# A change to a kernel

A Trainium2 kernel in raw Bass. Each change is traced through the code before it is run; then its result is given, and at the end why.

## The inputs

From the reference program:

~~~python
D_MODEL = 1024
BATCH = 1
SEQ = 256
DEPTH = 2
HEAD_DIM = 64
N_RET = 6
N_NSA = 6
N_KV = 2
HPG = N_NSA // N_KV
N_GM = 4
GM_DIM = 64
RET_W = N_RET * HEAD_DIM
NSA_W = N_NSA * HEAD_DIM
GM_W = N_GM * GM_DIM
MIX_W = RET_W + NSA_W + GM_W
RET_CHUNK = 128
CMP_LEN = 32
CMP_STRIDE = 16
SEL_BLOCK = 64
N_SEL = 16
WINDOW = 512
Q_BLOCK = 128
GM_CHUNK = 128
N_BUCKETS = 32
MAX_DISTANCE = 128
ROPE_THETA = 10000.0
D_FF = -(-8 * D_MODEL // (3 * 256)) * 256
SPLIT_SIZES = (RET_W, RET_W, RET_W, RET_W, NSA_W, 3 * 2 * N_KV * HEAD_DIM, 3 * N_NSA, 2 * GM_W)
IN_W = sum(SPLIT_SIZES)
EPS = 1e-6
BIG = 1e9
NEG = -1e30
DEPTH_2 = 1
D_MIX = D_MODEL
GLA_WIDTH = D_MIX // 2
S5_WIDTH = D_MIX - GLA_WIDTH
GLA_HEADS = 4
GLA_DV = GLA_WIDTH // GLA_HEADS
GLA_DK = GLA_DV // 2
GLA_LOWRANK = 16
GLA_TAU = 16.0
GLA_CHUNK = 64
S5_CH = 16
S5_GROUPS = S5_WIDTH // S5_CH
S5_STATE = 64
DT_MIN = 1e-3
DT_MAX = 1e-1
N_EXPERTS = 32
TOP_K = 4
D_FF_2 = D_MODEL
SWIGLU_ALPHA = 1.702
SWIGLU_LIMIT = 7.0
def setup_inputs(seed=0):
    out = dict(first_inputs(seed))
    for name, value in second_inputs(seed + 1).items():
        if name != "x":
            out[name + "_2"] = value
    return out
def setup_inputs(seed=0):
    import zlib
    import numpy as np
    out = dict(_drawn_inputs(seed))
    spreads = {}
    factors = {'nsa_q_gain': 8.0,
     'nsa_k_gain': 8.0,
     'gm_b': 3.543,
     'mix_post_g_2': 3.163,
     'ffn_post_g_2': 4.708,
     'b_alpha_2': 2.954,
     'gla_norm_g_2': 3.2,
     's5_lambda_re_2': 200.0,
     's5_lambda_im_2': 2.74,
     's5_log_dt_2': 2.872,
     's5_b_re_2': 13.504,
     's5_b_im_2': 10.036,
     's5_c_re_2': 3.508,
     's5_c_im_2': 3.536,
     's5_glu_b_2': 8.0,
     'router_b_2': 4.303,
     'exp_b_gu_2': 8.0,
     'exp_b_down_2': 8.0}
    for name, (base, spread) in spreads.items():
        noise = np.random.default_rng([zlib.crc32(name.encode()), seed]).standard_normal(out[name].shape)
        drawn = base * np.exp(spread * noise) if base else spread * noise
        out[name] = __import__('jax').numpy.asarray(drawn.astype(out[name].dtype))
    for name, factor in factors.items():
        out[name] = (out[name] * factor).astype(out[name].dtype)
    return out
~~~

## The kernel

This version passes the check below. Parts that the changes do not touch are left out, as marked.

~~~python
from contextlib import ExitStack
import numpy as np
import concourse.bass as bass
from concourse import mybir
F32 = mybir.dt.float32
I32 = mybir.dt.int32
U32 = mybir.dt.uint32
ALU = mybir.AluOpType
ACT = mybir.ActivationFunctionType
AX_X = mybir.AxisListType.X
P = 128
T, TT = 256, 2
D, KC = 1024, 8
# ... lines 14 to 35 left out
PC_N = 568 + 128
K_ID, K_GAIN, K_FLIP, K_COS, K_SIN, K_DEC, K_TRI = 0, 128, 136, 264, 328, 392, 392 + 6 * 256
K_CM = K_TRI + 128
K_SUT, K_ONE, K_IOTA, K_E32, K_RST, K_SEL, K_GM = (K_CM + 32 + i for i in (0, 128, 256, 384, 416, 672, 800))
K_I32 = K_GM + 128
K_BDK, K_BDV = K_I32 + 32, K_I32 + 38
K_EM = K_BDV + 6
K_ALL = K_EM + 128
N_EXPERTS = 32
SWIGLU_ALPHA, SWIGLU_LIMIT = 1.702, 7.0
TWO_PI = 6.283185307179586
TWO_PI_HI = 6.28125
ROUND = 1.5 * 2 ** 23
Q_MPRE, Q_FPRE, Q_ADB, Q_BAL, Q_LRE, Q_LIM, Q_LDT, Q_D, Q_GLB, Q_WA, Q_WL, Q_RW, Q_C, Q_RB, Q_BD = (
# ... lines 50 to 59 stand in the diff
    k[:, K_ID:K_ID + P] = np.eye(P)
    k[:, K_FLIP:K_FLIP + P] = np.eye(P)[::-1]
# ... lines 62 to 64 left out
    k[:, K_COS:K_COS + 64] = np.cos(ang).reshape(P, 64)
    k[:, K_SIN:K_SIN + 64] = np.sin(ang).reshape(P, 64)
    t = np.arange(T)
    for h in range(NH):
        lg = np.log(1.0 - 2.0 ** (-5.0 - h))
        d = t[None, :] - p[:, None]
        k[:, K_DEC + h * T:K_DEC + (h + 1) * T] = np.where(d >= 0, np.exp(np.maximum(d, 0) * lg), 0.0) * HD ** -0.5
    k[:, K_TRI:K_TRI + P] = p[None, :] >= p[:, None]
    end = 16 * np.arange(NCMP) + 31
    k[:, K_CM:K_CM + 30] = ((np.arange(TT)[None, :, None] * P + p[:, None, None]) >= end).reshape(P, 30)
    k[:, K_SUT:K_SUT + P] = p[:, None] < p[None, :]
    k[:, K_ONE:K_ONE + P] = 1.0
    k[:, K_IOTA:K_IOTA + P] = p % 64
    k[:, K_E32:K_E32 + 32] = np.arange(32)
    k[:, K_RST:K_RST + T] = t % 64 != 0
    k[:, K_SEL:K_SEL + P] = (p % 32 == 0)[:, None]
# ... lines 81 to 87 stand in the diff
    k = np.zeros((WIN_BUCKETS, 1024), np.float32)
    dist = 255 - np.arange(511)
# ... lines 90 to 96 left out
class Link:
# ... lines 98 to 103 left out
    def to(self, ins, sem, value):
        ins.then_inc(sem, 1)
        self.eng.wait_ge(sem, value)
# ... lines 107 to 122 left out
SLOTS, SLOT_TURNS = 10, 5
# ... lines 124 to 155 left out
def counts_before(steps):
    at, out = 0, {}
# ... lines 158 to 161 left out
PE2 = counts_before([("n_t", 2), ("al_p", 1), ("al_m", 1), ("ke_p", 1), ("sc_p", 1), ("dl_p", 1), ("o_p", 1), ("ot_p", 1), ("gl_p", 1),
# ... lines 163 to 166 left out
DVE2 = counts_before([("u_ang", 1), ("u_cs", 1), ("u_cm", 1), ("x_add_0", 1), ("n_y_0", 1), ("x_add_1", 1), ("n_xn_1", 1),
    ("n_hd_1", 4), ("u_ed", 1), ("al_d", 1), ("al_b", 1), ("al_q", 1), ("sc_d", 2), ("st_d", 1), ("go_d", 2), ("s5_d", 1), ("w_x2_0", 2), ("w_x2_1", 2), ("w_h1", 1),
    ("m_ch", 1), ("m_top", 1), ("m_gd", 1), ("m_cnt", 1), ("m_tab", 1), ("r_done", 2)])
def program(nc, a, out, scratch):
    ctx = ExitStack()
    with ctx:
# ... lines 173 to 187 left out
        par = sb("par", [P, PC_N])
        bm = sb("bm", [P, NH, T])
        K = sb("K", [P, K_ALL])
        tmp = sb("tmp", [P, 1536])
        st = sb("st", [P, 256])
# ... lines 193 to 198 left out
        PS = ctx.enter_context(nc.psum_tensor("PS", [P, 8, 512], F32))
        mix = xn
        hTf = hT[:, :, :].rearrange("p k t -> p (k t)")
        ws = ring[:, 4:6, :].rearrange("p s n -> p (s n)")
        mixT = ws[:, 0:2048].rearrange("p (k t) -> p k t", k=KC)
        S = [ws[:, 2048 + 384 * i:2432 + 384 * i] for i in range(4)]
# ... lines 205 to 213 left out
        tbf = tb[:, :, :, :].rearrange("p a b c -> p (a b c)")
        ident = K[:, K_ID:K_ID + P]
# ... lines 216 to 226 left out
        p2 = pf[:, 4096:4096 + Q_N]
        g_ffn = K[:, K_DEC:K_DEC + 1024]
# ... lines 229 to 241 left out
        macc = [tmp[:, 512 + 512 * i:1024 + 512 * i] for i in range(2)]
        vv2 = tmp[:, 0:1024].rearrange("p (t c) -> p t c", t=TT)
        blf = late[:, 13 * T:13 * T + 4 * NCMP * 16]
        cs, mc, s5v, ph = blf[:, 0:8], blf[:, 900:932], blf[:, 300:492], blf[:, 500:516]
        paux = par[:, 0:512]
        og, sgate = xn[:, :, 0:512], xn[:, :, 512:1024]
        sct = [half.rearrange("p (c t) -> p c t", c=4) for half in (par[:, 0:512], pf[:, Q_N + 4096:Q_N + 4608])]
        osq = hTf[:, 1024:2048]
# ... lines 250 to 252 left out
        zt = [K[:, K_DEC:K_DEC + 1024].rearrange("p (a n) -> p a n", a=2), xn[:, :, 512:1024]]
        yq = tTf[:, 1024:2048]
        dtile = [t.rearrange("p (a n) -> p a n", a=2) if len(t.shape) == 2 else t for t in (bmf[:, 0:1024], xn[:, :, 0:512], xn[:, :, 0:512], ssm[:, 0:2, :])]
# ... lines 256 to 270 stand in the diff
        shift_f, gain_f = mc[:, 16:24], mc[:, 24:32]
        mix_i = bmf[:, 416:432].bitcast(U32)
        item_i = bmf[:, 432:544].bitcast(I32)
        def slot_of(r, s):
            at = (6 * r + s) % SLOTS
# ... lines 276 to 282 stand in the diff
            s_ek s_gt s_gh s_sc s_sd s_ex s_sw s_tp s_pt s_pv s_t0 s_e3 s_c1 s_c2 s_c3 s_c4 s_c5 s_c6 s_bv s_c7 s_c8 s_c9 s_c10 s_c11
# ... lines 284 to 290 stand in the diff
        freed = [sem(f"freed{i}") for i in range(RING)]
        block = ctx.enter_context(nc.Block())
        def source(key, l):
# ... lines 294 to 303 left out
            return a["w_down"][l, :, 4 * n * D:(4 * n + m) * D], m * D
# ... lines 305 to 308 left out
        def _(sp):
            sp.dma_start(x[:, 0, :], a["x"][0, 0:P, :]).then_inc(g.s_id, 16)
            for n, (key, l) in enumerate(LOADS):
                if key[0] == "params":
                    sp.wait_ge(g.s_wo, TT * DEPTH)
                    sp.dma_start(p2, a["params_2"]).then_inc(g.r_par, 16)
                    sp.dma_start(ssm.rearrange("p i n -> p (i n)"), a["ssm_matrices"]).then_inc(g.r_ssm, 16)
                    sp.dma_start(g_row, a["ada_b_gates"].broadcast_to([P, 2048])).then_inc(g.r_row, 16)
                    sp.dma_start(post, a["post_gains"].broadcast_to([P, 2048])).then_inc(g.r_row, 16)
# ... lines 318 to 330 left out
                if n == LAYER_RING - 1:
                    sp.wait_ge(g.s_b0, 1)
                    sp.dma_start(scratch, brow).then_inc(g.s_b1, 16)
                    sp.dma_start(K[:, K_FLIP:K_ALL], a["constants"][:, K_FLIP:K_ALL]).then_inc(g.s_k, 16)
# ... lines 335 to 338 left out
            for s in FIRST_ORDER:
                sp.wait_ge(freed[s], USES_BEFORE[s] + 1)
                sp.dma_start(slot_of(0, s), a["exp_w"][0, s]).then_inc(landed[s], 16)
            sp.wait_ge(landed[3], 16 * LOADS_BEFORE[3] + 16)
            sp.dma_start(slot_of(1, 3), a["exp_w"][1, 3]).then_inc(landed[3], 16)
            sp.wait_ge(g.pe2, PE2["gl_p"] + 1)
            sp.wait_ge(landed[0], 16 * LOADS_BEFORE[0] + 16)
            sp.dma_start(slot_of(1, 0), a["exp_w"][1, 0]).then_inc(landed[0], 16)
            sp.wait_ge(g.dve2, DVE2["s5_d"] + 1)
            sp.wait_ge(landed[2], 16 * LOADS_BEFORE[2] + 16)
            sp.dma_start(slot_of(1, 2), a["exp_w"][1, 2]).then_inc(landed[2], 16)
            sp.wait_ge(g.pe2, PE2["m_bd"] + 1)
            sp.wait_ge(g.u_pa, 7)
            sp.wait_ge(g.dve2, DVE2["m_cnt"] + 1)
            sp.wait_ge(landed[1], 16 * LOADS_BEFORE[1] + 16)
            sp.dma_start(slot_of(1, 1), a["exp_w"][1, 1]).then_inc(landed[1], 16)
# ... lines 355 to 357 left out
            for e in range(1, N_EXPERTS):
                before, done = done, items_until(e - 1)
                for s in range(4 if e == 1 else 0, RING):
# ... lines 361 to 363 left out
                    sp.dma_start(slot_of(e % SLOT_TURNS, s), a["exp_w"][e, s]).then_inc(landed[s], 16)
            for t in range(TT):
                sp.wait_ge(g.dve2, DVE2["r_done"] + t + 1)
# ... lines 367 to 369 left out
        def _(act):
            link = Link(act, g.s_act)
            act.dma_start(K[:, 0:K_FLIP], a["constants"][:, 0:K_FLIP]).then_inc(g.s_id, 16)
# ... lines 373 to 381 left out
            for l in range(DEPTH):
                def turned(done, n, t, gain):
                    for c in range(4, 8):
                        ins = nc.scalar.activation(hT[:, c, P * t:P * t + P], PS[:, 5 + 2 * t, P * (c - 4):P * (c - 4) + P], ACT.Copy,
                                                   scale=gain[:, c:c + 1])
# ... lines 387 to 394 left out
                for t in range(TT):
                    act.wait_ge(g.s_xt, TT * l + t + 1)
                    turned(g.s_ha, TT * l, t, (K[:, K_GAIN:K_GAIN + 8], par[:, PC_ATTN:PC_ATTN + 8])[l])
                    if l == 0 and t == 0:
                        act.dma_start(par[:], a["layer_params"][0]).then_inc(g.s_par, 16)
# ... lines 400 to 407 left out
                def keys_turned(br, bank):
                    for gr in range(2):
                        for h2 in range(2):
                            rows = slice(64 * gr, 64 * gr + 64)
                            ins = nc.scalar.activation(tT[64 * h2:64 * h2 + 64, 9 + 2 * br + gr, :], PS[rows, bank, 0:256], ACT.Copy,
                                                       scale=par[rows, PC_KG + 1 + br:PC_KG + 2 + br])
# ... lines 414 to 417 left out
                def exps(p):
                    for i in range(2):
# ... lines 420 to 422 left out
                        link(nc.scalar.activation(s[:, 0:256], s[:, 0:256], ACT.Exp, scale=-1.0, bias=st[:, 64 + 2 * c + 1:64 + 2 * c + 2],
                                                  accum_out=st[:, 96 + 2 * c + 1:96 + 2 * c + 2]))
                        link.to(nc.scalar.activation(s[:, 256:384], s[:, 256:384], ACT.Exp, scale=-1.0, bias=st[:, 64 + 2 * c:64 + 2 * c + 1],
                                                     accum_out=st[:, 96 + 2 * c:96 + 2 * c + 1]), g.s_ex, l * 12 + c + 1)
# ... lines 427 to 489 left out
                if l + 1 < DEPTH:
                    act.dma_start(par[:], a["layer_params"][l + 1]).then_inc(g.s_par, 16)
# ... lines 492 to 520 left out
            def shifted(c, t, bank, col):
                return nc.scalar.activation(hT[:, c, P * t:P * t + P], PS[:, bank, P * (c % 4):P * (c % 4) + P], ACT.Identity,
                                            bias=mc[:, col + c:col + c + 1], scale=mc[:, col + 8 + c:col + 9 + c])
            act.wait_ge(g.pe2, PE2["n_t"] + 1)
# ... lines 525 to 531 left out
            act.wait_ge(g.pe2, PE2["n_t"] + 2)
# ... lines 533 to 543 left out
            act.wait_ge(g.pe2, PE2["al_p"] + 1)
            copied(alr, PS[0:16, 5, 0:256], g.act2, ACT2["al_e"] + 1)
            act.wait_ge(g.pe2, PE2["al_m"] + 1)
# ... lines 547 to 581 left out
            act.wait_ge(g.pe2, PE2["ke_p"] + 1)
            copied(ke.rearrange("p t c -> p (t c)"), PS[:, 0, :], g.act2, ACT2["ke_e"] + 1)
            def gelu_tanh(q0, q1, value):
                act.wait_ge(g.y_g1, value)
# ... lines 586 to 591 left out
            act.wait_ge(g.pe2, PE2["o_p"] + 1)
# ... lines 593 to 597 left out
            act.wait_ge(g.pe2, PE2["ot_p"] + 1)
            link.to(nc.scalar.activation(hT[:, 0:4, :].rearrange("p (b c) t -> p b (c t)", b=2), PS[:, 6:8, :], ACT.Copy, scale=p2[:, Q_GG:Q_GG + 1]),
                    g.act2, ACT2["ot_e"] + 1)
            act.wait_ge(g.pe2, PE2["gl_p"] + 1)
            for q in range(4):
                link.to(nc.scalar.activation(yw[:, 256 * q:256 * q + 256], PS[:, q // 2, 256 * (q % 2):256 * (q % 2) + 256], ACT.Tanh,
                                             scale=0.25, bias=s5v[:, GLB][:, q:q + 1]), g.act2, ACT2["gl_s"] + q + 1)
            act.wait_ge(g.dve2, DVE2["s5_d"] + 1)
            for q in range(4):
                act.dma_start(bgu[32 * q:32 * q + 32, :], a["exp_b_gu"][:, 512 * q:512 * q + 512]).then_inc(g.m_bg, 16)
            def mixed_squares(t, nh):
                act.wait_ge(g.pe2, PE2["w_o"] + 2 * t + nh + 1)
# ... lines 610 to 625 left out
            act.wait_ge(g.pe2, PE2["w_t0"] + 1)
            copied(hT[:, :, 0:P], PS[:, 6:8, :].rearrange("p b (c n) -> p (b c) n", c=4), g.act2, ACT2["w_h0"] + 1)
            act.wait_ge(g.pe2, PE2["w_lc"] + 1)
            copied(lrow, PS[:, 0, 0:32], g.act2, ACT2["w_lc"] + 1)
            act.wait_ge(g.pe2, PE2["w_lr0"] + 1)
            copied(lgT[:, 0, :], PS[:, 2, 0:P], g.act2, ACT2["w_l0"] + 1)
            residual_squares(1)
            act.wait_ge(g.pe2, PE2["w_t1"] + 2)
            copied(hT[:, 4:8, P:2 * P], PS[:, 1, :].rearrange("p (c n) -> p c n", c=4), g.act2, ACT2["w_h1"] + 1)
            act.wait_ge(g.pe2, PE2["w_lr1"] + 1)
            copied(lgT[:, 1, :], PS[:, 3, 0:P], g.act2, ACT2["w_l1"] + 1)
# ... lines 637 to 643 stand in the diff
            items = act.value_load(item_i[0:1, ENDS_AT + 31:ENDS_AT + 32], min_val=N_EXPERTS, max_val=MAX_ITEMS)
            with act.Fori(0, items) as n:
# ... lines 646 to 661 stand in the diff
            def rsqrt(src, n, parts=P, dst=None):
                y, q = st[0:parts, 160:160 + n] if dst is None else dst, st[0:parts, 184:184 + n]
                link(v.tensor_scalar(sti[0:parts, 0:n], src.bitcast(I32), 1, None, ALU.logical_shift_right))
                link(v.tensor_scalar(y.bitcast(I32), sti[0:parts, 0:n], -1.0, 1597463007.0, ALU.mult, ALU.add))
                for _ in range(3):
                    link(v.scalar_tensor_tensor(q, y, -0.5, y, ALU.mult, ALU.mult))
                    link(v.tensor_tensor(q, q, src, ALU.mult))
                    link(v.scalar_tensor_tensor(y, q, 1.5, y, ALU.add, ALU.mult))
                return y
            def mean_eps(n, width, parts=P):
                s = st[0:parts, 208:208 + n]
                link(v.tensor_scalar(s, s, 1.0 / width, EPS, ALU.mult, ALU.add))
                return s
# ... lines 675 to 686 left out
            def modulated(m):
                for i in range(2):
                    n = 2 * m + i
                    slot, use = PLACE[("ada", n), 1]
                    v.wait_ge(landed[slot], 16 * use + 16)
                    if i == 0 and m >= 1:
                        v.wait_ge(g.d_ps, m)
                    wt = ring[:, slot, :].rearrange("p (k n) -> p k n", k=KC)
                    link(v.tensor_scalar(macc[i], wt[:, 0, :], cs[:, 0:1], None, ALU.mult))
                    for k in range(1, KC - 1):
                        link(v.scalar_tensor_tensor(macc[i], wt[:, k, :], cs[:, k:k + 1], macc[i], ALU.mult, ALU.add))
                    ins = v.scalar_tensor_tensor(macc[i], wt[:, KC - 1, :], cs[:, KC - 1:KC], macc[i], ALU.mult, ALU.add)
                    link.to(ins, g.d_acc, n + 1)
                    v.sem_inc(freed[slot], 1)
            def modulation_taken(m):
# ... lines 702 to 709 left out
                at, i = 8 * m, m // 3
# ... lines 711 to 1054 left out
            v.wait_ge(g.pe2, PE2["n_t"] + 2)
# ... lines 1056 to 1085 left out
            def rotated_back(q):
                v.wait_ge(g.u_pa, q + 2)
# ... lines 1088 to 1127 left out
            v.wait_ge(g.u_pa, 1)
            v.wait_ge(g.pe2, PE2["sc_p"] + 1)
# ... lines 1130 to 1132 left out
            v.wait_ge(g.pe2, PE2["dl_p"] + 1)
# ... lines 1134 to 1182 left out
            def ranked(t):
                v.wait_ge(g.pe2, PE2[f"w_ls{t}"] + 1)
# ... lines 1185 to 1195 left out
            v.wait_ge(g.pe2, PE2["w_t1"] + 1)
            link.to(v.tensor_copy(hT[:, 0:4, P:2 * P], PS[:, 0, :].rearrange("p (c n) -> p c n", c=4)), g.dve2, DVE2["w_h1"] + 1)
            def expert_row(ch, e, value):
                ch.to(v.tensor_scalar(esel, K[:, K_EM:K_EM + P], K[:, bass.ds(e + K_I32, 1)], None, ALU.mult), g.m_es, value)
# ... lines 1200 to 1204 left out
            idx = mst[:, 96:112].rearrange("p (t k) -> p t k", t=TT)[:, :, 0:4].unsqueeze(3).broadcast_to([P, TT, 4, 32])
            link(v.tensor_tensor(hot8, K[:, K_E32:K_E32 + 32].unsqueeze(1).unsqueeze(1).broadcast_to([P, TT, 4, 32]), idx, ALU.is_equal))
# ... lines 1207 to 1209 left out
            expert_row(link, 0, 1)
            v.wait_ge(g.pe2, PE2["m_rk"] + 1)
            rk = PS[:, 0, 0:64].rearrange("p (t e) -> p t e", t=TT)
            link(v.scalar_tensor_tensor(rank, rk, 1.0, chosen, ALU.add, ALU.mult))
# ... lines 1214 to 1238 stand in the diff
            v.wait_ge(g.act2, ACT2["m_exp"] + 1)
            top = mst[:, 0:8].rearrange("p (t k) -> p t k", t=TT)
            link(v.tensor_reduce(mst[:, 8:10], top, AX_X, ALU.add))
            link(v.reciprocal(mst[:, 8:10], mst[:, 8:10]))
            link(v.tensor_tensor(top, top, mst[:, 8:10].unsqueeze(2).broadcast_to([P, TT, 4]), ALU.mult))
# ... lines 1244 to 1252 stand in the diff
            link(v.tensor_tensor(tmp[:, 32:63], tmp[:, 32:63], K[:, K_E32 + 1:K_E32 + 32], ALU.add))
            link.to(v.tensor_copy(item_i[:, ENDS_AT:ENDS_AT + 32], tmp[:, 32:64]), g.dve2, DVE2["m_cnt"] + 1)
            modulated(link, 1)
            half = MAX_ITEMS // 2
            below = tmp[:, 512:512 + 32 * half].rearrange("p (j e) -> p j e", j=half)
            for j in (0, half):
                link(v.tensor_tensor(below, tmp[:, 32:64].unsqueeze(1).broadcast_to([P, half, 32]),
                                     K[:, K_IOTA + j:K_IOTA + j + half].unsqueeze(2).broadcast_to([P, half, 32]), ALU.is_le))
                link(v.tensor_reduce(owner[:, j:j + half], below, AX_X, ALU.add))
            link(v.tensor_scalar(owner, owner, float(N_EXPERTS - 1), None, ALU.min))
            link(v.tensor_copy(item_i[:, 0:MAX_ITEMS], owner))
# ... lines 1264 to 1315 stand in the diff
                slot, use = PLACE[key, l]
                pe.wait_ge(landed[slot], 16 * use + 16)
                return ring[:, slot, :]
            def transposes(src, first, done):
                for c in range(KC):
                    for t in range(TT):
                        ins = pe.transpose(PS[:, first + c // 2, 256 * (c % 2) + 128 * t:256 * (c % 2) + 128 * t + 128],
                                           src[:, t, 128 * c:128 * c + 128], ident)
                ins.then_inc(done, 1)
            def turn_x(t, done):
                for c in range(KC):
                    ins = pe.transpose(PS[:, 4 + 2 * t + c // 4, P * (c % 4):P * (c % 4) + P], x[:, t, P * c:P * c + P], ident)
                ins.then_inc(done, 1)
            def summed(m):
                for i in range(2):
                    pe.wait_ge(g.d_acc, 2 * m + i + 1)
                    bank = 4 + 2 * ((m + 1) % 2) + i
                    if m % 3 == 2:
                        ins = pe.matmul(PS[:, bank, :], K[:, K_ONE:K_ONE + P], macc[i], start=True, stop=True)
                    else:
                        for c in range(4):
                            ins = pe.matmul(PS[:, bank, c:c + 1], macc[i][:, P * c:P * c + P], K[:, K_ONE:K_ONE + 1], start=True, stop=True)
                ins.then_inc(g.d_ps, 1)
# ... lines 1339 to 1346 left out
            for l in range(DEPTH):
# ... lines 1348 to 1393 left out
                def turn_queries():
                    pe.wait_ge(g.s_n1, l + 1)
                    for c in range(4):
                        for t in range(TT):
                            bank, o = ((4, 0), (4, 256), (5, 0), (3, 0))[c]
# ... lines 1399 to 1428 left out
                def values(p):
                    pe.wait_ge(g.s_pt, l * 12 + 2 * p + 2)
                    at, vs = [], []
# ... lines 1432 to 1436 left out
                    first = p // 3 == 0 and p % 3 in (0, 2)
                    for i, (rows, bank, o) in enumerate(at):
                        pe.matmul(PS[rows, bank, o:o + 256], vs[i][0], PT[i][:, 0:256], start=first, stop=False, skip_group_check=True)
                    for i, (rows, bank, o) in enumerate(at):
                        pe.matmul(PS[rows, bank, o + 128:o + 256], vs[i][1], PT[i][:, 256:384], start=False, stop=False,
                                  skip_group_check=True).then_inc(g.s_pv, 1)
# ... lines 1443 to 1463 left out
                def compressed_keys():
                    pe.wait_ge(g.s_c6, l + 1)
                    pe.transpose(PS[:, 5, 0:30], kc[0:30, 2, :], ident[0:30, 0:30]).then_inc(g.s_c7, 1)
# ... lines 1467 to 1844 left out
            def logits(t):
                pe.matmul(PS[:, 2 + t, 256:288], lgT[:, t, :], K[:, K_I32:K_I32 + 32], start=True, stop=True).then_inc(g.pe2, 1)
            pe.wait_ge(g.dve2, DVE2["w_x2_0"] + 2)
            turn_residual(0, 6, range(KC))
            pe.wait_ge(g.u_pa, 6)
            for k in range(KC):
                pe.matmul(PS[:, 0, 0:32], K[:, K_ONE:K_ONE + P], rws[:, 32 * k:32 * k + 32], start=k == 0, stop=False)
            pe.matmul(PS[:, 0, 0:32], ident, p2[:, Q_RB:Q_RB + 32], start=False, stop=True).then_inc(g.pe2, 1)
# ... lines 1853 to 1871 left out
            sut, one = K[:, K_SUT:K_SUT + P], K[:, K_ONE:K_ONE + P]
# ... lines 1873 to 1876 left out
            pe.matmul(PS[:, 0, 64:96], one, chosen[:, 1, :], start=False, stop=True).then_inc(g.pe2, 1)
# ... lines 1878 to 1891 stand in the diff
            pe.wait_ge(g.dve2, DVE2["m_gd"] + 1)
            for t in range(TT):
                for j in range(4):
                    ins = pe.matmul(PS[32 * j:32 * j + 32, 1, P * t:P * t + P], gates[:, t, :], ident, start=True, stop=True, skip_group_check=True)
# ... lines 1896 to 1958 stand in the diff
                for r in range(SLOT_TURNS):
                    with pe.Fori(items_until(SLOT_TURNS * m + (r - 1)), items_until(SLOT_TURNS * m + r)) as n:
                        item(n, r)
            for r in range(N_EXPERTS % SLOT_TURNS):
# ... lines 1963 to 1975 stand in the diff
            pool.wait_ge(g.s_k, 16)
            for l in range(DEPTH):
                pool.wait_ge(g.s_par, 16 * l + 16)
                wsp = par[:, PC_WS:PC_WS + 512].rearrange("p (g t) -> p g t", g=4)
                link.to(pool.tensor_tensor(wsp, wsp, K[:, K_TRI:K_TRI + P].unsqueeze(1).broadcast_to([P, 4, P]), ALU.mult), g.s_ws, l + 1)
                cos, sin = (K[:, o:o + 64].rearrange("p (t f) -> p t f", t=TT).unsqueeze(2).broadcast_to([P, TT, 6, 32]) for o in (K_COS, K_SIN))
# ... lines 1982 to 2052 left out
            for slot in range(RING):
                pool.wait_ge(landed[slot], LOADS_BEFORE[slot] * 16 + 16)
                pool.sem_inc(g.m_w, 1)
            pool.wait_ge(g.dve2, DVE2["m_tab"] + 1)
            items = pool.value_load(item_i[0:1, ENDS_AT + 31:ENDS_AT + 32], min_val=N_EXPERTS, max_val=MAX_ITEMS)
            with pool.Fori(1, items) as n:
                e = pool.value_load(item_i[0:1, bass.ds(n, 1)], min_val=0, max_val=N_EXPERTS - 1)
                for slot in range(RING):
                    pool.wait_ge(landed[slot], (e + LOADS_BEFORE[slot]) * 16 + 16)
                    pool.sem_inc(g.m_w, 1)
def layouts(i):
# ... lines 2064 to 2079 left out
    lp[:, :, PC_ATTN:PC_ATTN + 8] = f["attn_norm"].reshape(DEPTH, KC, P).transpose(0, 2, 1)
    lp[:, :, PC_FFN:PC_FFN + 8] = f["ffn_norm"].reshape(DEPTH, KC, P).transpose(0, 2, 1)
    for half in range(2):
        rows = slice(64 * half, 64 * half + 64)
# ... lines 2084 to 2086 left out
        lp[:, rows, PC_PE:PC_PE + 32] = pe.transpose(0, 3, 1, 2).reshape(DEPTH, 64, 32)
    lp[:, :, PC_GB:PC_GB + 4] = f["gm_b"].transpose(0, 2, 1)
    lp[:, :, PC_WS:PC_WS + 512] = f["gm_ws"].transpose(0, 3, 1, 2).reshape(DEPTH, P, 512)
    lp[:, 0:64, PC_W2:PC_W2 + 128] = f["cmp_w2"].transpose(0, 2, 1, 3).reshape(DEPTH, 64, 128)
# ... lines 2091 to 2094 left out
    w2 = f["w_in_2"][0]
    cols = np.concatenate([w2[:, 1552:2064], w2[:, 0:1536]], axis=1)
# ... lines 2097 to 2105 stand in the diff
    a["post_gains"] = np.concatenate([f["mix_post_g_2"], f["ffn_post_g_2"]], axis=1)
    q = np.zeros((P, Q_N), np.float32)
    def column(at, v):
        q[:, at:at + v.size // P] = v.reshape(-1, P).T
# ... lines 2110 to 2120 left out
    q[:, Q_WL:Q_WL + 128] = w2[:, 1536:1552].reshape(KC, P, 16).transpose(1, 0, 2).reshape(P, 128)
# ... lines 2122 to 2124 left out
    q[:, Q_BD:Q_BD + 1024] = np.tile(f["exp_b_down_2"][0], (4, 1))
# ... lines 2126 to 2128 left out
        tile, rows, half = g // 8, 16 * (g % 8), 64 * (g % 2)
# ... lines 2130 to 2142 left out
    scratch = nc.dram_tensor("bias_rows", (NH, 512), F32, kind="Internal").ap()
    program(nc, a, out, scratch)
    return run(nc, [arrays], core_ids=[0]).results[0]["out"]
~~~

## The check

Each version is built for the chip and then run in the instruction-level simulator with its race detector on. The run must end, and the outputs must be finite and agree with the reference within bounds. A version can fail by a data race, a semaphore race, a deadlock, NaN or inf, wrong values, a read of memory that it has not written, or a refusal by the build. The simulator fills memory that was never written with NaN and refuses most reads of bytes that still belong to an earlier tile.

## Change 1, to the kernel above

~~~diff
--- before.py
+++ after.py
@@ -50,10 +50,12 @@
     0, 8, 16, 64, 66, 82, 98, 114, 118, 122, 378, 506, 762, 770, 802)
 Q_GG = 802 + 1024
 Q_N = Q_GG + 2
-ENDS_AT = 64
+ENDS_AT = 66
 DT, MAG, ANG, SIN_, COS_, T1, T2, ABR, ABI, FRE, FIM, GLB = (slice(16 * i, 16 * i + 16) for i in range(12))
-MOE_STEPS = 9
-MAX_ITEMS = N_EXPERTS + 16
+MOE_STEPS = 6
+MAX_ITEMS = N_EXPERTS + 32
+ITEM = 32
+SCATTER_ROUNDS = (((0, 0), (0, 2), (1, 1), (1, 3)), ((0, 1), (0, 3), (1, 0), (1, 2)))
 def shape_constants():
     k = np.zeros((P, K_ALL), np.float32)
     p = np.arange(P)
@@ -81,7 +83,7 @@
     k[:, K_GM:K_GM + P] = (p[:, None] <= p[None, :]) & (p[:, None] // 64 == p[None, :] // 64)
     k[:, K_BDK:K_BDK + 6] = (p // 64)[:, None] == (np.arange(6) % 2)[None, :]
     k[:, K_BDV:K_BDV + 6] = (p // NCMP)[:, None] == np.arange(6)[None, :]
-    k[:, K_EM:K_EM + P] = (p % 64 // 32)[:, None] == (p // 64)[None, :]
+    k[:, K_EM:K_EM + P] = (p // 32)[:, None] == (p // 32)[None, :]
     k[:, K_I32:K_I32 + 32] = (p % 32)[:, None] == np.arange(32)[None, :]
     return k
 def bucket_constants():
@@ -256,15 +258,15 @@
         gst = [K[:, K_DEC + 1024:K_DEC + 1280], K[:, K_DEC + 1280:K_DEC + 1536], tmp[:, 1024:1280]]
         glu_w = post.rearrange("p (k n) -> p k n", k=4)
         bgu = bmf[:, 1024:1536]
-        mgs, mth = tmp[:, 512:1024], K[:, K_DEC + 1024:K_DEC + 1536]
+        mgs, mth = tmp[:, 512:768], K[:, K_DEC + 1024:K_DEC + 1280]
         gT = bmf[:, 768:1024]
-        mus, aT, ysb, xg = (tbf[:, 512 * i:512 * i + 512] for i in range(4))
+        mus, aT, ysb, xg = (tbf[:, 512 * i:512 * i + 256] for i in range(4))
         hot1, hotw = (tbf[:, 2048 + 256 * i:2304 + 256 * i].rearrange("p (t m) -> p t m", t=TT) for i in range(2))
         pwT = tbf[:, 2560:2816]
         mst = bmf[:, 0:128]
         gates, chosen, rank = (bmf[:, 128 + 64 * i:192 + 64 * i].rearrange("p (t e) -> p t e", t=TT) for i in range(3))
         oh2, esel = bmf[:, 320:352], bmf[:, 640:768]
-        xr = par[:, 0:512]
+        xr = par[:, 0:256]
         lgT = tbf[:, 1536:1792].rearrange("p (t n) -> p t n", t=TT)
         lrow = bmf[:, 544:576]
         rw, rws = p2[:, Q_RW:Q_RW + 256], tmp[:, 1280:1536]
@@ -276,7 +278,7 @@
             if at >= 8:
                 return late[:, 0:4096] if at == 8 else tenth[:]
             return mega[:, 4096 * at:4096 * at + 4096]
-        oacc = hTf.rearrange("p (t n) -> p t n", t=TT)
+        normed = hTf.rearrange("p (t n) -> p t n", t=TT)
         tmp2 = tmp[:, 0:1024]
         hot8, gated8 = (tmp[:, 576 + 256 * i:832 + 256 * i].rearrange("p (t k e) -> p t k e", t=TT, k=4) for i in range(2))
         names = """s_dve s_act s_x s_id s_k s_oh s_par s_b0 s_b1 s_b2 s_b3 s_b4 s_bm s_tab s_xf s_xt s_hd s_ha s_y s_pj s_pd s_pa s_n1 s_n2 s_tq s_tk s_eq
@@ -284,7 +286,7 @@
             s_c12 s_c13 s_c14 s_c15 s_na s_nb s_rope s_t1 s_e1 s_rs s_rd s_rp s_rq s_rg s_rm s_g1 s_g2 s_g3 s_ws s_gp s_gm s_mg s_mge
             s_mr s_mre s_wo s_xa s_xt2 s_hd2 s_ha2 s_dg s_rb s_re s_gu s_gr s_pf s_th s_actv s_dn s_df s_out r_par r_ssm r_row r_glu
             d_acc d_ps d_ev u_p u_ea qk_p qk_e vo_p vo_e u_de u_e u_bu u_bd u_sc u_pd u_c u_y y_g1 y_g2 y_gd u_pl u_pa m_bg m_p m_xg m_xr
-            m_xt m_xge m_w m_hw m_pw m_pwe  m_gs m_th m_a m_at m_ate m_y m_ye m_s m_sd m_es m_dve m_f m_fs pe2 act2 dve2""".split()
+            m_xt m_xge m_w m_hw m_pw m_pwe  m_gs m_th m_a m_at m_ate m_y m_ye m_s m_es m_dve m_f m_fs pe2 act2 dve2""".split()
         sems = {n: sem(n) for n in names}
         g = type("Semaphores", (), sems)
         landed = [sem(f"landed{i}") for i in range(RING)]
@@ -637,7 +639,7 @@
             act.wait_ge(g.dve2, DVE2["m_top"] + 1)
             link.to(nc.scalar.activation(mst[:, 0:8], mst[:, 0:8], ACT.Exp), g.act2, ACT2["m_exp"] + 1)
             act.wait_ge(g.m_xg, 1)
-            nc.scalar.activation(xr, PS[:, 3, :], ACT.Copy).then_inc(g.m_xr, 1)
+            nc.scalar.activation(xr, PS[:, 3, 0:256], ACT.Copy).then_inc(g.m_xr, 1)
             act.wait_ge(g.pe2, PE2["m_gp"] + 1)
             copied(gT, PS[:, 1, 0:256], g.act2, ACT2["m_gc"] + 1)
             act.wait_ge(g.dve2, DVE2["m_cnt"] + 1)
@@ -646,16 +648,20 @@
                 act.wait_ge(g.m_gs, n + 1)
                 nc.scalar.activation(mth, mgs, ACT.Tanh, scale=0.5 * SWIGLU_ALPHA).then_inc(g.m_th, 1)
                 act.wait_ge(g.m_xg, n + 2)
-                nc.scalar.activation(xr, PS[:, 3, :], ACT.Copy).then_inc(g.m_xr, 1)
+                nc.scalar.activation(xr, PS[:, 3, 0:256], ACT.Copy).then_inc(g.m_xr, 1)
                 act.wait_ge(g.m_at, n + 1)
-                nc.scalar.activation(aT, PS[:, 4, :], ACT.Copy, scale=0.5).then_inc(g.m_ate, 1)
+                nc.scalar.activation(aT, PS[:, 2, 0:256], ACT.Copy, scale=0.5).then_inc(g.m_ate, 1)
                 act.wait_ge(g.m_y, n + 1)
                 act.sem_inc(freed[5], 1)
-                act.wait_ge(g.m_s, 2 * n + 2)
-                nc.scalar.activation(ysb, PS[:, 2, :], ACT.Copy).then_inc(g.m_ye, 1)
+                act.wait_ge(g.m_s, n + 1)
+                nc.scalar.activation(ysb, PS[:, 1, 0:256], ACT.Copy).then_inc(g.m_ye, 1)
             for t in range(TT):
-                act.wait_ge(g.m_f, t + 1)
-                nc.scalar.activation(tbf[:, 1024 * t:1024 * t + 1024], oacc[:, t, :], ACT.Square, accum_out=st[:, 230 + t:231 + t]).then_inc(g.m_fs, 1)
+                if t == 0:
+                    act.wait_ge(g.m_s, items + 1)
+                else:
+                    act.wait_ge(g.m_f, 1)
+                nc.scalar.activation(tbf[:, 1024 * t:1024 * t + 1024].rearrange("p (b n) -> p b n", b=2), PS[:, 4 + 2 * t:6 + 2 * t, :], ACT.Square,
+                                     accum_out=st[:, 230 + t:231 + t]).then_inc(g.m_fs, 1)
         @block.vector
         def _(v):
             link = Link(v, g.s_dve)
@@ -1214,25 +1220,25 @@
             link(v.tensor_scalar(rank, rank, -1.0, None, ALU.add))
             def gather_rows(ch, e, value):
                 for t in range(TT):
-                    ins = v.tensor_scalar(hot1[:, t, 0:64], K[:, K_IOTA:K_IOTA + 64], rank[:, t, bass.ds(e, 1)], st[:, 238 + t:239 + t], ALU.is_equal, ALU.mult)
+                    ins = v.tensor_scalar(hot1[:, t, 0:ITEM], K[:, K_IOTA:K_IOTA + ITEM], rank[:, t, bass.ds(e, 1)], st[:, 238 + t:239 + t], ALU.is_equal, ALU.mult)
                     if t == 0:
                         ch(ins)
                     else:
                         ch.to(ins, g.m_p, value)
             def scatter_rows(ch, e, value):
                 for t in range(TT):
-                    ins = v.tensor_scalar(hotw[:, t, :], K[:, K_IOTA:K_IOTA + P], rank[:, t, bass.ds(e, 1)], gates[:, t, bass.ds(e, 1)], ALU.is_equal, ALU.mult)
+                    ins = v.tensor_scalar(hotw[:, t, :].rearrange("p (j n) -> p j n", j=4),
+                                          K[:, K_IOTA:K_IOTA + ITEM].unsqueeze(1).broadcast_to([P, 4, ITEM]), rank[:, t, bass.ds(e, 1)], gates[:, t, bass.ds(e, 1)], ALU.is_equal, ALU.mult)
                     if t == 0:
                         ch(ins)
                     else:
                         ch.to(ins, g.m_hw, value)
-                for t in range(TT):
-                    ch(v.tensor_scalar(rank[:, t, bass.ds(e, 1)], rank[:, t, bass.ds(e, 1)], -64.0, None, ALU.add))
+                ch(v.tensor_scalar(rank[:, :, bass.ds(e, 1)], rank[:, :, bass.ds(e, 1)], -float(ITEM), None, ALU.add))
             def modulated(ch, value):
                 v.wait_ge(g.m_xt, value)
-                to = xg.rearrange("p (c h n) -> p c h n", c=4, h=2)
-                scale, bias = (m.rearrange("p (h c) -> p c h", h=2).unsqueeze(3).broadcast_to([P, 4, 2, 64]) for m in (gain_f, shift_f))
-                ch(v.tensor_tensor(to, PS[:, 3, :].rearrange("p (c h n) -> p c h n", c=4, h=2), scale, ALU.mult))
+                to = xg.rearrange("p (c q n) -> p c q n", c=2, q=4)
+                scale, bias = (m.rearrange("p (q c) -> p c q", q=4).unsqueeze(3).broadcast_to([P, 2, 4, ITEM]) for m in (gain_f, shift_f))
+                ch(v.tensor_tensor(to, PS[:, 3, 256:512].rearrange("p (c q n) -> p c q n", c=2, q=4), scale, ALU.mult))
                 ch.to(v.tensor_tensor(to, to, bias, ALU.add), g.m_xge, value)
             ch = Link(v, g.m_dve)
             gather_rows(ch, 0, 1)
@@ -1244,9 +1250,11 @@
             link(v.tensor_tensor(gated8, hot8, top.unsqueeze(3).broadcast_to([P, TT, 4, 32]), ALU.mult))
             link.to(v.tensor_reduce(gates, gated8.rearrange("p t k e -> p t e k"), AX_X, ALU.add), g.dve2, DVE2["m_gd"] + 1)
             ends, owner = tmp[:, 0:32], tmp[:, 64:64 + MAX_ITEMS]
-            link(v.tensor_scalar(ends, PS[:, 0, 64:96], 64.5, None, ALU.is_gt))
-            for lim_ in (128.5, 192.5):
-                link(v.scalar_tensor_tensor(ends, PS[:, 0, 64:96], lim_, ends, ALU.is_gt, ALU.add))
+            whole = tmp[:, 128:160].bitcast(I32)
+            link(v.tensor_scalar(ends, PS[:, 0, 64:96], -1.0, 0.0, ALU.add, ALU.max))
+            link(v.tensor_copy(whole, ends))
+            link(v.tensor_scalar(whole, whole, 5, None, ALU.logical_shift_right))
+            link(v.tensor_copy(ends, whole))
             link(v.tensor_tensor_scan(tmp[:, 32:64], K[:, K_ONE:K_ONE + 32], ends, 0.0, ALU.mult, ALU.add))
             link(v.tensor_scalar(tmp[:, 63:64], tmp[:, 63:64], float(N_EXPERTS), None, ALU.add))
             link(v.tensor_copy(item_i[:, ENDS_AT - 1:ENDS_AT], K[:, K_E32:K_E32 + 1]))
@@ -1264,52 +1272,35 @@
             link.to(v.tensor_copy(item_i[:, MAX_ITEMS:MAX_ITEMS + 1], owner[:, MAX_ITEMS - 1:MAX_ITEMS]), g.dve2, DVE2["m_tab"] + 1)
             items = v.value_load(item_i[0:1, ENDS_AT + 31:ENDS_AT + 32], min_val=N_EXPERTS, max_val=MAX_ITEMS)
             scatter_rows(ch, 0, 1)
-            v.wait_ge(g.pe2, PE2["m_bd"] + 1)
-            for b, bank in enumerate((2, 4, 6)):
-                link(v.tensor_copy(oacc[:, b // 2, 512 * (b % 2):512 * (b % 2) + 512], PS[:, bank, :]))
-            link.to(v.tensor_copy(oacc[:, 1, 512:1024], PS[:, 7, :]), g.m_sd, 1)
-            def add_half(ch, t, value):
-                for h in range(2):
-                    o = oacc[:, t, 512 * h:512 * h + 512]
-                    ins = v.tensor_tensor(o, o, PS[:, 6 + h, :], ALU.add)
-                    if h == 0:
-                        ch(ins)
-                    else:
-                        ch.to(ins, g.m_sd, value)
             with v.Fori(0, items) as n:
                 ch.enter(n, MOE_STEPS)
                 after = v.value_load(item_i[0:1, bass.ds(n + 1, 1)], min_val=0, max_val=N_EXPERTS - 1)
                 v.wait_ge(g.m_xg, n + 1)
                 gather_rows(ch, after, n + 2)
                 v.wait_ge(freed[3], n + SUMS_BEFORE)
-                ch.to(v.tensor_scalar(mgs, PS[:, 0, :], SWIGLU_LIMIT, None, ALU.min), g.m_gs, n + 1)
-                ch(v.tensor_scalar(mus, PS[:, 1, :], SWIGLU_LIMIT, -SWIGLU_LIMIT, ALU.min, ALU.max))
+                ch.to(v.tensor_scalar(mgs, PS[:, 0, 0:256], SWIGLU_LIMIT, None, ALU.min), g.m_gs, n + 1)
+                ch(v.tensor_scalar(mus, PS[:, 0, 256:512], SWIGLU_LIMIT, -SWIGLU_LIMIT, ALU.min, ALU.max))
+                expert_row(ch, after, n + 2)
                 v.wait_ge(g.m_th, n + 1)
                 ch(v.scalar_tensor_tensor(mth, mth, 1.0, mgs, ALU.add, ALU.mult))
                 ch.to(v.scalar_tensor_tensor(mus, mus, 1.0, mth, ALU.add, ALU.mult), g.m_a, n + 1)
-                v.wait_ge(g.m_s, 2 * n + 1)
-                add_half(ch, 0, 2 * n + 2)
-                expert_row(ch, after, n + 2)
                 v.wait_ge(g.m_pw, n + 1)
+                ch.to(v.tensor_copy(pwT, PS[:, 1, 256:512]), g.m_pwe, n + 2)
+                modulated(ch, n + 2)
                 scatter_rows(ch, after, n + 2)
-                modulated(ch, n + 2)
-                v.wait_ge(g.m_s, 2 * n + 2)
-                ch.to(v.tensor_copy(pwT, PS[:, 5, 0:256]), g.m_pwe, n + 2)
-                add_half(ch, 1, 2 * n + 3)
             ch.leave(items)
-            for t in range(TT):
-                v.wait_ge(g.m_s, 2 * items + t + 1)
-                o = oacc[:, t, :].rearrange("p (b n) -> p b n", b=2)
-                v.tensor_tensor(o, o, PS[:, 3 * t:3 * t + 2, :], ALU.add).then_inc(g.m_f, 1)
-                v.wait_ge(g.m_f, t + 1)
             v.wait_ge(g.u_pa, 7)
-            link(v.tensor_tensor(tmp[:, 0:1024], oacc[:, 0, :], g_ffn, ALU.mult))
+            v.wait_ge(g.m_s, items + 1)
+            gain_rows = g_ffn.rearrange("p (b n) -> p b n", b=2)
+            v.tensor_tensor(normed[:, 1, :].rearrange("p (b n) -> p b n", b=2), PS[:, 6:8, :], gain_rows, ALU.mult).then_inc(g.m_f, 1)
+            v.wait_ge(g.m_f, 1)
+            v.wait_ge(g.m_fs, 1)
+            link(v.tensor_tensor(normed[:, 0, :].rearrange("p (b n) -> p b n", b=2), PS[:, 4:6, :], gain_rows, ALU.mult))
             v.wait_ge(g.m_fs, 2)
             link(v.tensor_copy(st[:, 208:210], st[:, 230:232]))
             y2 = rsqrt(mean_eps(2, D), 2)
-            link.to(v.scalar_tensor_tensor(x[:, 0, :], tmp[:, 0:1024], y2[:, 0:1], x[:, 0, :], ALU.mult, ALU.add), g.dve2, DVE2["r_done"] + 1)
-            link(v.tensor_tensor(tmp[:, 0:1024], oacc[:, 1, :], g_ffn, ALU.mult))
-            link.to(v.scalar_tensor_tensor(x[:, 1, :], tmp[:, 0:1024], y2[:, 1:2], x[:, 1, :], ALU.mult, ALU.add), g.dve2, DVE2["r_done"] + 2)
+            for t in range(TT):
+                link.to(v.scalar_tensor_tensor(x[:, t, :], normed[:, t, :], y2[:, t:t + 1], x[:, t, :], ALU.mult, ALU.add), g.dve2, DVE2["r_done"] + t + 1)
         @block.tensor
         def _(pe):
             def arrived(key, l):
@@ -1878,14 +1869,14 @@
             def gather(value):
                 pe.wait_ge(g.m_p, value)
                 for t in range(TT):
-                    for h in range(2):
-                        ins = pe.matmul(PS[64 * h:64 * h + 64, 3, :], hot1[:, t, 0:64], x[:, t, 512 * h:512 * h + 512],
+                    for q in range(4):
+                        ins = pe.matmul(PS[32 * q:32 * q + 32, 3, 0:256], hot1[:, t, 0:ITEM], x[:, t, 256 * q:256 * q + 256],
                                         start=t == 0, stop=t == 1, skip_group_check=True)
                 ins.then_inc(g.m_xg, 1)
             def turn_gathered(value):
                 pe.wait_ge(g.m_xr, value)
-                for c in range(4):
-                    ins = pe.transpose(PS[:, 3, P * c:P * c + P], xr[:, P * c:P * c + P], ident)
+                for c in range(2):
+                    ins = pe.transpose(PS[:, 3, 256 + P * c:256 + P * c + P], xr[:, P * c:P * c + P], ident)
                 ins.then_inc(g.m_xt, 1)
             idle_products(1, 4)
             gather(1)
@@ -1896,63 +1887,67 @@
             ins.then_inc(g.pe2, 1)
             turn_gathered(1)
             pe.wait_ge(g.act2, ACT2["m_gc"] + 1)
-            for b, bank in enumerate((2, 4, 6, 7)):
-                rows_b = slice(32 * b, 32 * b + 32)
-                ins = pe.matmul(PS[:, bank, :], gT[rows_b, P * (b // 2):P * (b // 2) + P], p2[rows_b, Q_BD + 512 * (b % 2):Q_BD + 512 * (b % 2) + 512],
-                                start=True, stop=True)
+            def summed(t, j):
+                return PS[:, 4 + 2 * t + j // 2, 256 * (j % 2):256 * (j % 2) + 256]
+            for first, pairs in zip((True, False), SCATTER_ROUNDS):
+                for t, j in pairs:
+                    rows = slice(32 * j, 32 * j + 32)
+                    ins = pe.matmul(summed(t, j), gT[rows, P * t:P * t + P], p2[rows, Q_BD + 256 * j:Q_BD + 256 * j + 256],
+                                    start=first, stop=False, skip_group_check=True)
             ins.then_inc(g.pe2, 1)
             pe.wait_ge(g.m_bg, 64)
             pe.wait_ge(g.dve2, DVE2["m_cnt"] + 1)
             items = pe.value_load(item_i[0:1, ENDS_AT + 31:ENDS_AT + 32], min_val=N_EXPERTS, max_val=MAX_ITEMS)
-            def scatter_half(t, value):
-                pe.wait_ge(g.m_sd, value)
-                for h in range(2):
-                    rows = slice(64 * h, 64 * h + 64)
-                    ins = pe.matmul(PS[:, 6 + h, :], pwT[rows, P * t:P * t + P], ysb[rows, :], start=True, stop=True)
+            def bias_rows(value):
+                pe.wait_ge(g.m_es, value)
+                pe.matmul(PS[:, 0, :], esel, bgu, start=True, stop=False, skip_group_check=True)
+            def scatter(value):
+                pe.wait_ge(g.m_pwe, value)
+                pe.wait_ge(g.m_ye, value)
+                for pairs in SCATTER_ROUNDS:
+                    for t, j in pairs:
+                        rows = slice(32 * j, 32 * j + 32)
+                        ins = pe.matmul(summed(t, j), pwT[rows, P * t:P * t + P], ysb[rows, :], start=False, stop=False, skip_group_check=True)
                 ins.then_inc(g.m_s, 1)
             def item(n, r):
-                pe.wait_ge(g.m_es, n + 1)
-                for b in range(2):
-                    rows = slice(64 * b, 64 * b + 64)
-                    pe.matmul(PS[:, b, :], esel[rows, :], bgu[rows, :], start=True, stop=False, skip_group_check=True)
                 pe.wait_ge(g.m_xge, n + 1)
                 for s in range(4):
                     pe.wait_ge(g.m_w, n * RING + s + 1)
                     for kk in range(2):
                         k = 2 * s + kk
-                        o = P * (k % 4) + 64 * (k // 4)
-                        for b in range(2):
-                            for h in range(2):
-                                w = 2048 * kk + 1024 * b + 512 * h
-                                ins = pe.matmul(PS[64 * h:64 * h + 64, b, :], xg[:, o:o + 64], slot_of(r, s)[:, w:w + 512],
-                                                start=False, stop=k == KC - 1, skip_group_check=True)
+                        o = P * (k % 2) + ITEM * (k // 2)
+                        for j in range(4):
+                            w = 2048 * kk + 512 * j
+                            ins = pe.matmul(PS[32 * j:32 * j + 32, 0, :], xg[:, o:o + ITEM], slot_of(r, s)[:, w:w + 512],
+                                            start=False, stop=k == KC - 1, skip_group_check=True)
                     ins.then_inc(freed[s], 1)
                 gather(n + 2)
-                pe.wait_ge(g.m_pwe, n + 1)
-                pe.wait_ge(g.m_ye, n + 1)
-                scatter_half(0, 2 * n + 1)
-                pe.wait_ge(g.m_a, n + 1)
-                for c in range(4):
-                    ins = pe.transpose(PS[:, 4, P * c:P * c + P], mus[:, P * c:P * c + P], ident)
-                ins.then_inc(g.m_at, 1)
+                scatter(n + 1)
                 pe.wait_ge(g.m_hw, n + 1)
                 for t in range(TT):
-                    ins = pe.transpose(PS[:, 5, P * t:P * t + P], hotw[:, t, :], ident)
+                    ins = pe.transpose(PS[:, 1, 256 + P * t:256 + P * t + P], hotw[:, t, :], ident)
                 ins.then_inc(g.m_pw, 1)
                 turn_gathered(n + 2)
+                pe.wait_ge(g.m_a, n + 1)
+                for c in range(2):
+                    ins = pe.transpose(PS[:, 2, P * c:P * c + P], mus[:, P * c:P * c + P], ident)
+                ins.then_inc(g.m_at, 1)
+                bias_rows(n + 2)
                 pe.wait_ge(g.m_ate, n + 1)
+                pe.wait_ge(g.m_pwe, n + 2)
                 for c in range(KC):
                     s = 4 + c // 4
                     if c % 4 == 0:
                         pe.wait_ge(g.m_w, n * RING + s + 1)
-                    for h in range(2):
-                        o = 1024 * (c % 4) + 512 * h
-                        ins = pe.matmul(PS[64 * h:64 * h + 64, 2, :], aT[:, P * (c % 4) + 64 * (c // 4):P * (c % 4) + 64 * (c // 4) + 64],
-                                        slot_of(r, s)[:, o:o + 512], start=c == 0, stop=c == KC - 1, skip_group_check=True)
+                    o = P * (c % 2) + ITEM * (c // 2)
+                    for j in range(4):
+                        w = 1024 * (c % 4) + 256 * j
+                        ins = pe.matmul(PS[32 * j:32 * j + 32, 1, 0:256], aT[:, o:o + ITEM], slot_of(r, s)[:, w:w + 256],
+                                        start=c == 0, stop=c == KC - 1, skip_group_check=True)
                     if c == 3:
                         ins.then_inc(freed[s], 1)
                 ins.then_inc(g.m_y, 1)
-                scatter_half(1, 2 * n + 2)
+            bias_rows(1)
             def items_until(e):
                 return pe.value_load(item_i[0:1, bass.ds(e + ENDS_AT, 1)], min_val=0, max_val=MAX_ITEMS)
             with pe.Fori(0, N_EXPERTS // SLOT_TURNS) as m:
@@ -1963,13 +1958,7 @@
                 e = N_EXPERTS // SLOT_TURNS * SLOT_TURNS + r
                 with pe.Fori(items_until(e - 1), items_until(e)) as n:
                     item(n, r)
-            pe.wait_ge(g.m_ye, items + 1)
-            pe.wait_ge(g.m_pwe, items + 1)
-            for t in range(TT):
-                for h in range(2):
-                    rows = slice(64 * h, 64 * h + 64)
-                    ins = pe.matmul(PS[:, 3 * t + h, :], pwT[rows, P * t:P * t + P], ysb[rows, :], start=True, stop=True)
-                ins.then_inc(g.m_s, 1)
+            scatter(items + 1)
         @block.gpsimd
         def _(pool):
             link = Link(pool, g.u_pl)
@@ -2097,9 +2086,9 @@
     a["w_in_2"] = rows_first(cols[None], 512)[0]
     a["s5_glu_w"] = np.ascontiguousarray(f["s5_glu_w_2"][0].reshape(4, P, 512).transpose(1, 0, 2)).reshape(P, 2048)
     a["w_out_2"] = rows_first(f["w_out_2"], 512)[0]
-    a["exp_b_gu"] = f["exp_b_gu_2"][0]
+    a["exp_b_gu"] = np.ascontiguousarray(f["exp_b_gu_2"][0].reshape(N_EXPERTS, 2, 4, 256).transpose(0, 2, 1, 3)).reshape(N_EXPERTS, 2048)
     ew = np.empty((N_EXPERTS, RING, P, 4096), np.float32)
-    ew[:, 0:4] = f["exp_w_gu_2"][0].reshape(N_EXPERTS, 4, 2, P, 2048).transpose(0, 1, 3, 2, 4).reshape(N_EXPERTS, 4, P, 4096)
+    ew[:, 0:4] = f["exp_w_gu_2"][0].reshape(N_EXPERTS, 4, 2, P, 2, 4, 256).transpose(0, 1, 3, 2, 5, 4, 6).reshape(N_EXPERTS, 4, P, 4096)
     ew[:, 4:6] = f["exp_w_down_2"][0].reshape(N_EXPERTS, 2, 4, P, 1024).transpose(0, 1, 3, 2, 4).reshape(N_EXPERTS, 2, P, 4096)
     a["exp_w"] = ew
     a["ada_b_gates"] = np.concatenate([f["ada_b_2"][:, 2048:3072], f["ada_b_2"][:, 5120:6144]], axis=1)
~~~

### Trace

1. Hunks in order.
- Constants: ENDS_AT 66, MOE_STEPS 6, MAX_ITEMS 64, ITEM 32, SCATTER_ROUNDS; K_EM becomes a four-block diagonal.
- Views: mgs, mth, mus, aT, ysb, xg and xr narrow to 256; `oacc` becomes `normed`; `m_sd` goes.
- ACT: 256-wide copies from banks 3, 2 and 1; m_s waits of n+1; final squares read banks 4..7.
- DVE: 32-row one-hots, one rank decrement, new modulated layout, counts by a shift; the oacc adds go; new tail.
- PE: gather over four quadrants; down-bias and scatter accumulate in banks 4..7; bias_rows one item ahead; a new item order.
- Host: exp_b_gu and the gate/up weights reordered.

2. Item table. `item_i` has 112 columns. Owners take 0..63, the spare is 64, the zero is ENDS_AT-1 = 65, and ends take 66..97, so nothing overlaps. `ends` is max(c-1,0) >> 5: c=32 gives 0, c=33 gives 1, c=256 gives 7. With 1024 assignments the extras stay below 32, so items < 64. `whole` is tmp 128:160, clear of owner at 64:128. The shift has an int32 view in and out, as in rsqrt.

3. Does `below` reach something live? half=32 makes it tmp 512:1536, now including rws at 1280:1536. PE reads rws for w_lc, ahead of m_rk, and DVE has waited for m_rk. K_IOTA columns 32..63 hold 32..63, the right item numbers. Closed.

4. Step count. Per trip the plain `ch(` calls are gather_rows 1, mus 2, mth 3, modulated 4, scatter_rows t=0 5, rank decrement 6. MOE_STEPS = 6 matches; the same count on the removed code gives 9.

5. Layouts. Gather puts x columns 256q.. on partitions 32q... Transpose c yields feature 256q+128c+p, chunk 2q+c. gain_f split "(q c)" and xg offset P*(k%2)+32*(k//2) agree: k=5 gives c=1, q=2. esel[p,m] is one where the 32-blocks match and p%32=e, so quadrant j gets bgu row 32j+e, which is exp_b_gu columns 512j... The host order is (j, gate/up, 256). The weights are (kk, j, gate/up, 256), so w = 2048kk+512j fits. Down: mus chunk c is features 256(c//2)+128(c%2); aT offsets and slot columns 1024(c%4)+256j fit. Values hold.

6. Scatter layout. hotw repeats 32 ranks four times; its transpose gives pwT[32j+i, token]. K=32 rows j times ysb rows j lands in bank 4+2t+j//2, column 256(j%2). Non-chosen rank is -1, later -33 and lower, never 0..31. The single `[:, :, ds(e,1)]` decrement covers both tiles, and gather_rows for an item runs before that item's decrement.

7. Written bits. Round one has (0,0), (0,2), (1,1), (1,3) with start=True, one in each of banks 4, 5, 6, 7, clearing each whole bank. Round two writes the other half with start=False onto clear bits, so it overwrites. Later scatters add where bits are set. No later start touches banks 4..7: the item uses banks 0, 1, 2 and 3. The Trainium skill (PSUM) gives exactly this rule for groups sharing a bank.

8. Do different row tiles collide in one bank? Bank 4 gets row tile 0 first and row tile 1 four instructions later; row tile 1 was occupied by (1,1), issued after (0,0). The same holds for bank 5 (tile 2, then 3 after (1,3)). Banks 6 and 7 follow: (1,0) starts behind (0,1), which needed (1,1)'s tile, and (1,2) starts behind (0,3), which needed (1,3)'s. The TensorE page says matmuls start and end in program order; the rounds keep same-bank writes apart. Some modelling risk remains.

9. PE item n=0. m_xge 1 comes from modulated(link,1). Gates add to bias_rows(1), issued before the loops with m_es 1 from expert_row(link,0,1) and after the m_cnt wait, so the counts in bank 0 have been read. gather(2) needs m_p 2, which DVE gives after m_xg 1. scatter(1) needs m_pwe 1 and m_ye 1. Their first increments and the initial fill stand in left-out lines; the earlier code waited for the same values, so nothing printed changes them. m_hw 1 is from scatter_rows(0). turn_gathered(2) needs m_xr 2, ACT after m_gs 1, DVE after freed[3]. m_a 1 needs m_th 1. bias_rows(2) needs m_es 2, issued by DVE before its m_th wait. m_pwe 2 follows m_pw 1, already given. No cycle.

10. Middle n=10, bank conflicts. Bank 0: DVE reads for mgs and mus precede m_a 11; bias_rows(12) follows that wait. Bank 1: transposes to 256:512 come after scatter(11), which waited for m_ye 11, so ACT's previous ysb read is over; down products wait for m_pwe 12, so DVE's read is over; ACT reads y after m_y. Bank 2: next transposes follow m_ate. Bank 3: gather(12) follows m_xge 11, ACT reads after m_xg 12, transposes follow m_xr 12, DVE reads after m_xt 12. All ordered.

11. SBUF reuse. esel is rewritten after freed[3], behind bias_rows(n+1) on PE. pwT is rewritten after m_pw n+1, behind scatter(n+1). ysb is rewritten after m_s n+1. hotw is rewritten after m_pw. xr waits on m_xg n+2, behind turn_gathered(n+1). mus waits on freed[3] of the next item. xg waits on m_xt n+2. Each closes.

12. The removed DVE wait on m_bd guarded only the oacc copies. For PE's bias products, m_gc on ACT and m_gd on DVE put earlier bank readers behind them. DVE may meanwhile read banks 0 and 3, not 4..7.

13. Last trip and tail. scatter(items+1) needs m_pwe and m_ye items+1, both given by item items-1, and makes m_s items+1. ACT squares banks 4,5 while DVE multiplies banks 6,7. m_f 1 lets ACT read 6,7; m_fs 1 lets DVE read 4,5. ACT's output into tbf covers mus, aT, ysb and xg, whose readers finished. DVE's xg writes end before m_f 1. Each product has one PSUM input. x is rewritten after all gathers; y2 and gain are applied once.

14. Operands: K=32 at partition 96 and M=32 at output partition 96 both have legal starts; hotw's 3-D output with two fp32 pointer scalars is allowed. Redefining `summed` on PE comes after the modulation helper's use.

15. No fault follows from the printed lines. The riskiest new access is the cross-row-tile accumulation in banks 4..7, closed by SCATTER_ROUNDS with in-order matmuls; the tail bank swap is closed by m_f and m_fs. The forecast is a pass.

Verdict before the run: it passes the check (chance of passing: 86 in 100).

### Result

The version failed with a data race.

~~~text
PsumBankConflict: PSUM bank conflict (core 0): PE WRITE(PS) and the earlier PE WRITE(PS) both use PSUM bank 4, partitions 0-31, and nothing orders them: the earlier instruction is PE instruction #2086 and engine PE is only synchronized with PE instructions through #2083. PSUM collision: two Tensor Engine matmuls from different row tiles (stationary operands at SBUF partitions 0 and 32, tiling mode 32x128) write the same PSUM bank quadrant (partitions 0-127 and 0-127) without ordering. The PE array runs different row tiles of one tiling mode concurrently; on trn2 this is NRT error 1004 (PSUM_COLLISION) at 4 or more fp32 columns per matmul and silently wrong sums at 1-2 columns.
Prior Instruction I-7104 :  PE Matmult wait:S[act2]>=40 out=[dt.float32@PS_set+2048:[[4096, 128], [1, 256]]] in=[dt.float32@mega_set+31522:[[33060, 32], [1, 256]], dt.float32@bm_set+768:[[1536, 32], [1, 128]]] start_tensor_calc=True stop_tensor_calc=False tile_size=(32, 128) tile_position=(0, 0) 
Current Instruction I-7108 :  PE Matmult out=[dt.float32@PS_set+2304:[[4096, 128], [1, 256]]] in=[dt.float32@mega_set+1089698:[[33060, 32], [1, 256]], dt.float32@bm_set+49920:[[1536, 32], [1, 128]]] start_tensor_calc=False stop_tensor_calc=False tile_size=(32, 128) tile_position=(32, 0) 
~~~

## Trying a fix

The message names PE writes I-7104 and I-7108 in bank 4. The first is the down-bias product `(0,0)` at bytes 2048, row tile 0; the second is `(0,1)` at 2304, row tile 32. `start_tensor_calc` True then False marks rounds one and two. `SCATTER_ROUNDS` separates them by three products but puts no wait between; PE is synchronized only through #2083, before #2086. Step 8 took queue order for enough, which it is not across row tiles. The line at fault is the bias loop's `zip((True, False), SCATTER_ROUNDS)`; `scatter` has the same slip. Removing the `m_sd` handshake also left bias round two unordered before `scatter(1)`. A repair must make PE wait for each round's completion. Successive scatters are already ordered, through `m_s`, ACT and `m_ye`.

~~~diff
--- before.py
+++ after.py
@@ -287,5 +287,5 @@
             s_mr s_mre s_wo s_xa s_xt2 s_hd2 s_ha2 s_dg s_rb s_re s_gu s_gr s_pf s_th s_actv s_dn s_df s_out r_par r_ssm r_row r_glu
             d_acc d_ps d_ev u_p u_ea qk_p qk_e vo_p vo_e u_de u_e u_bu u_bd u_sc u_pd u_c u_y y_g1 y_g2 y_gd u_pl u_pa m_bg m_p m_xg m_xr
-            m_xt m_xge m_w m_hw m_pw m_pwe  m_gs m_th m_a m_at m_ate m_y m_ye m_s m_es m_dve m_f m_fs pe2 act2 dve2""".split()
+m_xt m_xge m_w m_hw m_pw m_pwe  m_gs m_th m_a m_at m_ate m_y m_ye m_s m_sd m_es m_dve m_f m_fs pe2 act2 dve2""".split()
         sems = {n: sem(n) for n in names}
         g = type("Semaphores", (), sems)
@@ -1895,5 +1895,9 @@
                     ins = pe.matmul(summed(t, j), gT[rows, P * t:P * t + P], p2[rows, Q_BD + 256 * j:Q_BD + 256 * j + 256],
                                     start=first, stop=False, skip_group_check=True)
+                if first:
+                    ins.then_inc(g.m_sd, 1)
+                    pe.wait_ge(g.m_sd, 1)
             ins.then_inc(g.pe2, 1)
+            pe.wait_ge(g.pe2, PE2["m_bd"] + 1)
             pe.wait_ge(g.m_bg, 64)
             pe.wait_ge(g.dve2, DVE2["m_cnt"] + 1)
@@ -1905,8 +1909,11 @@
                 pe.wait_ge(g.m_pwe, value)
                 pe.wait_ge(g.m_ye, value)
-                for pairs in SCATTER_ROUNDS:
+                for turn, pairs in enumerate(SCATTER_ROUNDS):
                     for t, j in pairs:
                         rows = slice(32 * j, 32 * j + 32)
                         ins = pe.matmul(summed(t, j), pwT[rows, P * t:P * t + P], ysb[rows, :], start=False, stop=False, skip_group_check=True)
+                    if turn == 0:
+                        ins.then_inc(g.m_sd, 1)
+                        pe.wait_ge(g.m_sd, value + 1)
                 ins.then_inc(g.m_s, 1)
             def item(n, r):
~~~

Every round uses four different banks, and PE now waits for its last product before another row tile enters any of them. The bias gives `m_sd` 1; scatter `value` gives `value + 1`, so counts 2 through `items + 2` match. The `pe2` wait closes the bias before `scatter(1)`. PE waits only on products already issued, so no cycle arises. Restoring one semaphore returns to the old count. The main risk is a second fault in the new item order that this one hid. Chance of passing: 84 in 100.

The patched version passed the check.

The run confirms that the waits between rounds, in the bias loop and `scatter`, cure the race; it was not on a chip. They give up overlap between the rounds. "A repair must make PE wait" is too strong: one bank per row tile would also serve. The offsets 2048 and 2304 in the message count fp32 elements, not bytes: a bank holds 512 of them, so both lie in bank 4. That bias round two was "left unordered before `scatter(1)`" rests on the left-out first `m_ye` and `m_pwe` increments; no run tested the `pe2` wait alone.

## Why change 1 failed

The deciding rule is in the message and in the Trainium skill (PSUM): different row tiles may not access one bank at the same time, and software must synchronise them. Disjoint columns do not help.

The earlier kernel kept row tiles apart: banks 2, 4, 6 and 7 for the bias rows, and `6 + h` or `3 * t + h` for the scatter.

Overlapping such writes is a real chip hazard. The three matmuls between them are no wait for completion, and no run tried on a chip whether these two writes overlap.

The trace in hindsight. Step 8 reached the right banks and row tiles and then closed them wrongly: "the rounds keep same-bank writes apart". It took in-order start and end to mean that one matmul finishes before a later one starts. The Trainium skill (TensorE) pairs that same order with matmuls on different row tiles running concurrently, starting about 4 ns apart.

Occupancy of tile 1 by (1,1) was an inference about timing, with no increment or wait behind it. For bank 6 it did not even apply directly: (1,0) uses tile 0, last held by (0,0) in bank 4.

The printed loops show no wait between the two rounds, and that was enough to foresee the conflict before the run. The patched version keeps the rounds and their banks and adds the missing waits.

Step 12 was wrong that the removed DVE wait on `m_bd` guarded only the `oacc` copies. With `m_sd` 1 after it, that wait also held PE's first scatter until the bias products were done.

Step 15 repeated the error by naming this very access the riskiest and calling it closed by "SCATTER_ROUNDS with in-order matmuls". The written-bit account in step 7 holds, but it concerns accumulation, not simultaneous access.

To carry over. When a change puts products with K below 128 from several row tiles into shared PSUM banks, list the row tile and bank of each matmul. Where two row tiles of one tiling mode share a bank and quadrant, look for a wait or an explicit drain between them and do not accept interleaving or queue order in its place.
